# A change to a kernel

A Trainium2 kernel in raw Bass. Each change is traced through the code before it is run; then its result is given, and at the end why.

## The inputs

From the reference program:

~~~python
D_MODEL = 1024
BATCH = 1
SEQ = 512
DEPTH = 2
N_META = 16
CHUNK = 128
Q_BLOCK = 128
CONV_W = 256
CONV_K = 3
RET_HEADS = 4
RET_DK = 64
RET_DV = 64
MLA_HEADS = 8
MLA_NOPE = 64
MLA_ROPE = 32
MLA_V = 64
MLA_QK = MLA_NOPE + MLA_ROPE
Q_LORA = 256
KV_LORA = 128
MIX_OUT = CONV_W + RET_HEADS * RET_DV + MLA_HEADS * MLA_V
D_FF = 4 * D_MODEL
ROPE_BASE = 10000.0
NORM_EPS = 1e-6
IN_SIZES = (CONV_W, CONV_W, CONV_W,
            RET_HEADS * RET_DK, RET_HEADS * RET_DK, RET_HEADS * RET_DV, RET_HEADS * RET_DV,
            Q_LORA, KV_LORA, MLA_ROPE)
D_IN = sum(IN_SIZES)
kernel_name = "hymba_conv_retention_mla_hybrid"
_drawn_inputs = setup_inputs
def setup_inputs(seed: int = 0) -> dict:
    key = jax.random.key(seed)
    ks = jax.random.split(key, 16)
    nrm = jax.random.normal
    def gain(k, shape):
        return 1.0 + 0.02 * nrm(k, shape, jnp.float32)
    return {
        "x": nrm(ks[0], (BATCH, SEQ, D_MODEL), jnp.float32),
        "meta_tokens": nrm(ks[1], (N_META, D_MODEL), jnp.float32),
        "attn_norm_g": gain(ks[2], (DEPTH, D_MODEL)),
        "w_in": nrm(ks[3], (DEPTH, D_MODEL, D_IN), jnp.float32) * D_MODEL ** -0.5,
        "conv_w": nrm(ks[4], (DEPTH, CONV_K, CONV_W), jnp.float32) * CONV_K ** -0.5,
        "ret_gn_g": gain(ks[5], (DEPTH, RET_HEADS, RET_DV)),
        "q_norm_g": gain(ks[6], (DEPTH, Q_LORA)),
        "w_uq": nrm(ks[7], (DEPTH, Q_LORA, MLA_HEADS * MLA_QK), jnp.float32) * Q_LORA ** -0.5,
        "kv_norm_g": gain(ks[8], (DEPTH, KV_LORA)),
        "w_ukv": nrm(ks[9], (DEPTH, KV_LORA, MLA_HEADS * (MLA_NOPE + MLA_V)), jnp.float32) * KV_LORA ** -0.5,
        "q_head_norm_g": gain(ks[10], (DEPTH, MLA_QK)),
        "k_head_norm_g": gain(ks[11], (DEPTH, MLA_QK)),
        "w_out": nrm(ks[12], (DEPTH, MIX_OUT, D_MODEL), jnp.float32) * MIX_OUT ** -0.5,
        "mlp_norm_g": gain(ks[13], (DEPTH, D_MODEL)),
        "w_mlp_in": nrm(ks[14], (DEPTH, D_MODEL, D_FF), jnp.float32) * D_MODEL ** -0.5,
        "w_mlp_out": nrm(ks[15], (DEPTH, D_FF, D_MODEL), jnp.float32) * D_FF ** -0.5,
    }
def setup_inputs(seed=0):
    import zlib
    import numpy as np
    out = dict(_drawn_inputs(seed))
    spreads = {}
    factors = {'ret_gn_g': 7.842,
     'q_norm_g': 8.0,
     'kv_norm_g': 8.0,
     'q_head_norm_g': 8.0,
     'k_head_norm_g': 8.0}
    for name, (base, spread) in spreads.items():
        noise = np.random.default_rng([zlib.crc32(name.encode()), seed]).standard_normal(out[name].shape)
        drawn = base * np.exp(spread * noise) if base else spread * noise
        out[name] = __import__('jax').numpy.asarray(drawn.astype(out[name].dtype))
    for name, factor in factors.items():
        out[name] = (out[name] * factor).astype(out[name].dtype)
    return out
~~~

## The kernel

This version passes the check below. Parts that the changes do not touch are left out, as marked.

~~~python
from contextlib import ExitStack
import concourse.bass as bass
from concourse import mybir
F32 = mybir.dt.float32
F32R = mybir.dt.float32r
BF16 = mybir.dt.bfloat16
ALU = mybir.AluOpType
ACT = mybir.ActivationFunctionType
AX = mybir.AxisListType.X
P = 128
DEPTH, D, SEQ, META = 2, 1024, 512, 16
T = META + SEQ
TH = T // 2
KT = D // P
EPS = 1e-6
CONV_W = 256
RH, RD = 4, 64
NH, NOPE, ROPE, DV = 8, 64, 32, 64
QK = NOPE + ROPE
HG = NH // 2
Q_LORA, KV_LORA = 256, 128
DFF = 4 * D
FG = 1024
NGRP = DFF // FG
NT = 5
OFF_B, OFF_C, OFF_H = 0, 256, 512
OFF_RQ, OFF_RK, OFF_RV, OFF_RG = 768, 1024, 1280, 1536
OFF_CQ, OFF_CKV = 1792, 2048
D_IN = 2208
TA = [(0, META)] + [(META + P * i, P) for i in range(NT - 1)]
TB = [(P * i, min(P, T - P * i)) for i in range(NT)]
N_IN, N_OUT = 18, 8
PRE_TILES = N_IN + N_OUT
GT = 16
L_TILES = PRE_TILES + GT * NGRP
PRE_HALVES = 32
L_HALVES = PRE_HALVES + GT * NGRP
PRE_BLOCKS = PRE_HALVES // 2
L_BLOCKS = L_HALVES // 2
WS = 4
SS = 2
HALVES = ([("T", n) for n in range(6)] + [("U", 0), ("U", 1)] + [("T", n) for n in range(6, 10)] + [("U", 2), ("U", 3)]
          + [("T", 10), ("T", 11)] + [("U", 4), ("U", 5)] + [("T", n) for n in range(12, PRE_TILES)])
TILE_HALF = {n: i for i, (kind, n) in enumerate(HALVES) if kind == "T"}
MLA_HALF = {n: i for i, (kind, n) in enumerate(HALVES) if kind == "U"}
SLOT = {}
# ... lines 47 to 53 left out
LOADS = {0: [4], 1: [5], 2: [6], 3: [7], 4: [8], 5: [9], 6: [10], 7: [11, 12, 13], 8: [14], 9: [15, 16, 17],
         10: [18], 11: [19], 12: [20], 13: [21, 22, 23], 14: [24], 15: [25], 16: [26], 17: [27],
         18: [28], 19: [29], 20: [30], 21: [31]}
FREED = {4: ("T", 0), 5: ("T", 1), 6: ("T", 2), 7: ("T", 3), 8: ("T", 4), 9: ("T", 5), 10: ("T", 6), 11: ("T", 7),
# ... lines 58 to 60 left out
GAPS = {n: [] for n in range(6, 15)}
# ... lines 62 to 68 left out
AUX_SEQ = [x for g in range(6, 15) for x in GAPS[g]]
AUX_BANK = {x: 4 + i % 4 for i, x in enumerate(AUX_SEQ)}
AUX_PREV = {x: (AUX_SEQ[i - 4] if i >= 4 else None) for i, x in enumerate(AUX_SEQ)}
CONSTS = {}
# ... lines 73 to 78 left out
N_CONST = _c
PARAMS = {}
# ... lines 81 to 85 left out
N_PARAM = _c
NEG = -1e30
def trunk(nc, x, meta, consts, maskneg, params, w_in, w_uq, w_ukv, w_out, w_mlp_in, w_mlp_out, out):
    with ExitStack() as ctx:
        at = [nc.sbuf_base + (-nc.sbuf_base) % 32]
        def own(name, shape, dt=F32):
            size = 4 if dt != BF16 else 2
            for s in shape[1:]:
                size *= s
            off = at[0]
            at[0] += size + (-size) % 32
            return nc.alloc_sbuf_tensor_at(name, shape, dt, offset=off), off
        def over(name, shape, off, dt=F32):
            return nc.alloc_sbuf_tensor_at(name, shape, dt, offset=off)
        def sem(name):
            return ctx.enter_context(nc.semaphore(name))
# ... lines 102 to 112 left out
        V, _ = own("V", [P, NT, NH * DV])
# ... lines 114 to 143 left out
        def over_h(name, shape):
            size = 4
            for s in shape[1:]:
                size *= s
            t = over(name, shape, hoff[0])
            hoff[0] += size + (-size) % 32
            assert hoff[0] <= hreg + 2 * KT * TB4
            return t
        SC_OFF = [0, 528, 928, 1200, 1344]
        sc = over_h("sc", [P, 2, 1360])
# ... lines 154 to 166 left out
        ps = ctx.enter_context(nc.psum_tensor("ps", [P, 8, 512], F32))
        psf = ps[:, :, :].rearrange("p b c -> p (b c)")
        def C(name, rows=P):
            o, w = CONSTS[name]
            return con[0:rows, o:o + w]
        def PAR(name, i=0, rows=P):
            o, _ = PARAMS[name]
            return par[0:rows, o + i:o + i + 1]
        def pair(b):
            return ps[:, b:b + 2, 0:TH]
        def two(ap):
            return ap.rearrange("p (a b) -> p a b", a=2)
        def s_bank(u):
            return 4 + 2 * (u % 2)
        def o_bank(tt):
            return 3 - tt % 2
        def meta_keys(u):
            if u < NH:
                return ps[0:META, u % 2, 0:META]
            return ps[0:META, s_bank(u) + 1, META:META + P]
        ident = C("ident")
        lat_sq = [sq0, tmp, acc]
# ... lines 189 to 202 left out
        xm_new, xm_hi, xm_lo, xm_sq = sem("xm_new"), sem("xm_hi"), sem("xm_lo"), sem("xm_sq")
        ms_done = sem("ms_done")
        std_new = sem("std_new")
        s_new, s_hi, s_lo = sem("s_new"), sem("s_hi"), sem("s_lo")
        tabs_new = sem("tabs_new")
        raw_new, raw_sq, raw_ms = sem("raw_new"), sem("raw_sq"), sem("raw_ms")
        lat_std, lat_new, lat_hi, lat_lo = sem("lat_std"), sem("lat_new"), sem("lat_hi"), sem("lat_lo")
        kr_tr, kr_read, kr_ss = sem("kr_tr"), sem("kr_read"), sem("kr_ss")
        u_done, u_sq, u_ss, u_std, u_read, u_tok = (sem("u_done"), sem("u_sq"), sem("u_ss"), sem("u_std"),
                                                    sem("u_read"), sem("u_tok"))
        tr_done, tr_read = sem("tr_done"), sem("tr_read")
        rq_new, rp_done, rp_read = sem("rq_new"), sem("rp_done"), sem("rp_read")
        rv_tr, rv_read = sem("rv_tr"), sem("rv_read")
        gz_new, gate_new = sem("gz_new"), sem("gate_new")
        yc_new, yc_hi, yc_lo = sem("yc_new"), sem("yc_hi"), sem("yc_lo")
        rs_done, rs_read, rs_mask, ro_done, ro_read, ro_ss, ro_std, ro_tok, ry_tr, yr_new, yr_hi, yr_lo = (
            sem(n) for n in ("rs_done", "rs_read", "rs_mask", "ro_done", "ro_read", "ro_ss", "ro_std", "ro_tok",
                             "ry_tr", "yr_new", "yr_hi", "yr_lo"))
        a_s, a_max, a_exp, a_tr, a_pt, a_ptm, a_pv, a_o, a_ytr, ya_hi, ya_lo = (
            sem(n) for n in ("a_s", "a_max", "a_exp", "a_tr", "a_pt", "a_ptm", "a_pv", "a_o", "a_ytr",
                             "ya_hi", "ya_lo"))
        fin_tr, fin_read, out_done = sem("fin_tr"), sem("fin_read"), sem("out_done")
        def settle(eng):
            eng.sem_inc(settled, 1)
        def tile_no(l, n):
            return (l + 1) * L_TILES + n + 1
        def half_no(l, i):
            return l * L_HALVES + i + 1
        W_PRIME = 2
        def grp(l, g, n, per=GT):
            return l * 0 + (l * NGRP + g) * per + n + 1
        block = ctx.enter_context(nc.Block())
        @block.sync
        def _(sp):
            sp.dma_start(con[:, :], consts).then_inc(con_in, 16)
            sp.dma_start(mneg[:, :], maskneg).then_inc(con_in, 16)
            sp.dma_start(par[:, :], params[0]).then_inc(par_in, 16)
            sp.dma_start(xmeta[0:META, :], meta).then_inc(x_in, 16)
            sp.dma_start(xin[:, :, :], x[0].rearrange("(t p) d -> p t d", p=P)).then_inc(x_in, 16)
            def load(l, j, dst, src):
                sp.wait_ge(w_lo, W_PRIME + l * L_HALVES + 2 * (j - 1))
                settle(sp)
                sp.dma_start(dst, src).then_inc(stage_in[j % SS], 16)
            def slab(j, w=256):
                return stage[:, j % SS, 0:KT * w].rearrange("p (k n) -> p k n", k=KT)
            with sp.Fori(0, DEPTH) as l:
                def win(col, w=256):
                    return w_in[l, :, col:col + w].rearrange("(k p) n -> p k n", p=P)
                def uq(c):
                    return w_uq[l, :, c * HG * QK:(c + 1) * HG * QK].rearrange("(k p) n -> p k n", p=P)
# ... lines 253 to 266 left out
                def group(g):
                    for c in range(4):
                        sp.wait_ge(w_lo, W_PRIME + l * L_HALVES + PRE_HALVES + g * GT + 2 * (c - 1))
                        settle(sp)
                        sp.dma_start(slab(c), w_mlp_in[l, :, bass.ds(g * FG + c * 256, 256)]
                                     .rearrange("(k p) n -> p k n", p=P)).then_inc(stage_in[c % SS], 16)
                    for c in range(4):
                        sp.wait_ge(w_lo, W_PRIME + l * L_HALVES + PRE_HALVES + g * GT + 2 * (c + 3))
                        settle(sp)
                        sp.dma_start(slab(c), w_mlp_out[l, bass.ds(g * FG, FG), c * 256:(c + 1) * 256]
                                     .rearrange("(k p) n -> p k n", p=P)).then_inc(stage_in[c % SS], 16)
# ... lines 278 to 289 left out
        def _(pe):
# ... lines 291 to 302 left out
            def gemm(no, slot, rh, rl, ready, order=range(KT)):
                b = 2 * (no % 2)
                for k in order:
                    if ready:
                        ready(k)
                    for w, r in ((wh, rh), (wh, rl), (wl, rh)):
                        for c in range(2):
                            last = mm(ps[:, b + c, 0:TH], w[:, slot, k * P:(k + 1) * P],
                                      r[:, k, c * TH:(c + 1) * TH],
                                      start=(k == order[0] and w is wh and r is rh),
                                      stop=(k == order[-1] and w is wl))
                return last
            def tile(l, n, rh, rl, ready=None, order=range(KT)):
                pe.wait_ge(w_lo, W_PRIME + half_no(l, TILE_HALF[n]))
                pe.wait_ge(t_read, tile_no(l, n - 2))
                gemm(n, SLOT[TILE_HALF[n]], rh, rl, ready, order).then_inc(t_done, 1)
            def mean_square(first_bank):
                for c in range(2):
                    last = mm(ps[:, first_bank + c, 0:TH], C("ones"), acc[:, c * TH:(c + 1) * TH],
                              start=True, stop=True)
                last.then_inc(ms_done, 1)
# ... lines 324 to 328 left out
                        def ready(k):
                            if kind == "first" and m == 0:
                                pe.wait_ge(xm_lo, l * KT + k + 1)
# ... lines 332 to 336 left out
                        def ready(k):
                            if m == 8:
                                pe.wait_ge(s_lo, (l * NGRP + g) * 8 + k + 1)
                        gemm(m, m % WS, yh, yl, ready).then_inc(t_done, 1)
            with pe.Fori(0, DEPTH) as l:
                def aux_free(item):
                    prev = AUX_PREV[item]
                    if prev is not None:
                        kind, i = prev
                        pe.wait_ge(u_read if kind == "u" else tr_read, l * 20 + i + 1)
# ... lines 347 to 371 left out
                def unit_transpose(u):
                    b = AUX_BANK[("tr", u)]
                    aux_free(("tr", u))
                    R = TA[u % NT][1]
                    pe.wait_ge(u_tok, l * 20 + u + 1)
                    settle(pe)
                    for h in range(HG):
                        last = nc.tensor.transpose(ps[0:QK, b, h * P:h * P + R],
                                                   qn[0:R, u % 3, h * QK:(h + 1) * QK], ident[0:R, 0:R])
                    last.then_inc(tr_done, 1)
                def gap(n):
                    for kind, i in GAPS.get(n, []):
                        (unit if kind == "u" else unit_transpose)(i)
                def swap_halves(i):
                    b = 4 + 2 * (i % 2)
                    pe.wait_ge(rq_new, l * 4 + i + 1)
                    if i >= 2:
                        pe.wait_ge(rp_read, l * 4 + i - 1)
                    for c in range(2):
                        last = mm(ps[:, b + c, 0:TH], C("perm"), rqk[:, i, c * TH:(c + 1) * TH],
                                  start=True, stop=True)
                    last.then_inc(rp_done, 1)
                for n in range(N_IN):
                    def ready(k):
                        if n == 0:
                            pe.wait_ge(xa_lo, l * KT + k + 1)
# ... lines 398 to 401 left out
                    if n == 4:
                        for i, ks in ((0, (0, 1)), (1, (2,))):
# ... lines 404 to 406 left out
                            for k in ks:
                                pe.wait_ge(raw_sq, l * 3 + k + 1)
                                for c in range(2):
                                    last = mm(ps[:, b + c, 0:TH], C("ones"),
                                              lat_sq[k][:, c * TH:(c + 1) * TH],
                                              start=(k == ks[0]), stop=(k == ks[-1]))
                            last.then_inc(raw_ms, 1)
                    if n == 5:
                        pe.wait_ge(lat_std, l * 2 + 1)
                        pe.wait_ge(raw_new, l * 4 + 4)
                        settle(pe)
                        for tt, (t0, R) in enumerate(TA):
                            last = nc.tensor.transpose(ps[0:R, 6, tt * ROPE:(tt + 1) * ROPE],
                                                       krT[96:P, t0:t0 + R], ident[96:P, 96:P])
                        last.then_inc(kr_tr, 1)
                    if n == 6:
# ... lines 423 to 432 left out
                    if n == 16:
                        pe.wait_ge(gz_new, l * 4 + 2)
                        pe.wait_ge(rp_read, l * 4 + 4)
                        for it, (t0, R) in enumerate(TB):
                            for f in range(2):
                                o = (it % 2) * 256 + f * P
                                last = nc.tensor.transpose(ps[0:R, 4 + it // 2, o:o + P],
                                                           raw[:, f, t0:t0 + R], ident)
                        last.then_inc(rv_tr, 1)
                def ret_scores(h):
                    f, r = h // 2, RD * (h % 2)
                    kk, qq = rqk[r:r + RD, 2 + f, :], rqk[r:r + RD, f, :]
                    if h == 0:
                        pe.wait_ge(rv_read, l + 1)
                        pe.wait_ge(rp_read, l * 4 + 4)
                    if h >= 1:
                        pe.wait_ge(rs_read, l * 16 + 4 * (h - 1) + 1)
                    for c in range(2):
                        last = mm(ps[:, 4 + c, 0:TH], kk[:, 0:P], qq[:, c * TH:(c + 1) * TH], start=True, stop=True)
                    last.then_inc(rs_done, 1)
                    if h >= 1:
                        pe.wait_ge(rs_read, l * 16 + 4 * (h - 1) + 2)
                    mm(ps[:, 6, 0:T - P], kk[:, P:2 * P], qq[:, P:T], start=True, stop=True).then_inc(rs_done, 1)
                    if h >= 1:
                        pe.wait_ge(rs_read, l * 16 + 4 * (h - 1) + 4)
                    o = 0
                    for j in (2, 3, 4):
                        j0, R = TB[j]
                        last = mm(ps[0:R, 7, o:o + T - j0], kk[:, j0:j0 + R], qq[:, j0:T], start=True, stop=True)
                        o += T - j0
                    last.then_inc(rs_done, 1)
                def ret_sum(h):
                    pe.wait_ge(rs_mask, l * 4 + h + 1)
                    if h == 0:
                        pe.wait_ge(t_read, tile_no(l, N_IN - 1))
                    for it, (i0, R) in enumerate(TB):
                        for jt in range(it + 1):
                            j0, K = TB[jt]
                            o = SC_OFF[jt] + i0 - j0
                            b, o2 = 2 * (h // 2) + it // 4, (it % 4) * P + (h % 2) * RD
                            last = mm(ps[0:R, b, o2:o2 + RD],
                                      sc[0:K, h % 2, o:o + R], vtok[0:K, jt, h * RD:(h + 1) * RD],
                                      start=(jt == 0), stop=(jt == it))
                    last.then_inc(ro_done, 1)
                ret_scores(0)
                ret_scores(1)
                ret_sum(0)
                ret_scores(2)
                ret_sum(1)
                ret_scores(3)
                ret_sum(2)
                def scores(u):
                    tt, h = u // NH, u % NH
                    q0, R = TA[tt]
                    L = q0 + R
                    b = s_bank(u)
                    if u < 2:
                        pe.wait_ge(rs_read, l * 16 + 16)
                    else:
                        pe.wait_ge(a_exp, l * 40 + u - 1)
                    if u == 0:
                        pe.wait_ge(tr_read, l * 20 + 20)
                    n0 = min(L, 512)
                    q = qT[0:QK, h, q0:q0 + R]
                    pieces = [(0, n0)] + ([(512, L)] if L > 512 else [])
                    d0 = q0 if tt else 0
                    for i, (c0, c1) in enumerate(pieces):
                        if i:
                            pe.wait_ge(a_ptm, l * 40 + u - 1)
                        mm(psf[0:R, b * 512 + c0:b * 512 + c1], q, kT[0:QK, h, c0:c1], start=True, stop=False)
                        m0 = max(c0, d0)
                        last = mm(psf[0:R, b * 512 + m0:b * 512 + c1], identb[0:R, 0:R],
                                  maskb[0:R, m0 - d0:c1 - d0], start=False, stop=True)
                    last.then_inc(a_s, 1)
                def p_transpose(u):
                    tt, h = u // NH, u % NH
                    R = TA[tt][1]
                    pe.wait_ge(a_exp, l * 40 + u + 1)
                    if u == 0:
                        pe.wait_ge(ro_read, l * 4 + 2)
                    if u >= 2:
                        pe.wait_ge(a_ptm, l * 40 + u - 1)
                    if tt:
                        if u >= 10:
                            pe.wait_ge(a_pt, l * 32 + u - 10 + 1)
                        for b in range(1, tt + 1):
                            nc.tensor.transpose(ps[:, u % 2, (b - 1) * P:b * P],
                                                pb[:, u % 3, META + (b - 1) * P:META + b * P], ident)
                    settle(pe)
                    nc.tensor.transpose(meta_keys(u), pb[0:R, u % 3, 0:META],
                                        ident[0:R, 0:R]).then_inc(a_tr, 1)
                def p_v(u):
                    tt, h = u // NH, u % NH
                    R = TA[tt][1]
# ... lines 527 to 529 left out
                    if u == 0:
                        pe.wait_ge(ro_read, l * 4 + 4)
                    if h == 0 and tt >= 2:
                        pe.wait_ge(ya_lo, l * NT + tt - 1)
# ... lines 534 to 541 left out
                def y_transpose(tt):
                    R = TA[tt][1]
                    pe.wait_ge(a_o, l * NT + tt + 1)
                    settle(pe)
                    for f in range(4):
                        last = nc.tensor.transpose(ps[:, o_bank(tt), f * P:f * P + R], yo[0:R, f * P:(f + 1) * P],
                                                   ident[0:R, 0:R])
                    last.then_inc(a_ytr, 1)
# ... lines 550 to 561 left out
                def ret_transpose(f):
                    pe.wait_ge(ro_tok, l + 1)
                    settle(pe)
                    for it, (t0, R) in enumerate(TB):
                        last = nc.tensor.transpose(psf[:, (4 + 2 * f) * 512 + t0:(4 + 2 * f) * 512 + t0 + R],
                                                   ort[0:R, it, f * P:(f + 1) * P], ident[0:R, 0:R])
                    last.then_inc(ry_tr, 1)
                for n in range(N_IN, PRE_TILES):
                    def ready(k):
                        if n == N_IN:
                            if k < 2:
                                pe.wait_ge(yc_lo, l * 2 + k + 1)
                            elif k < 4:
                                pe.wait_ge(yr_lo, l * 2 + k - 1)
                            elif k == 4:
                                y_transpose(NT - 1)
                                ret_transpose(0)
                                ret_transpose(1)
                                pe.wait_ge(ya_lo, l * NT + NT)
# ... lines 581 to 587 left out
            for t in range(4):
                for f in range(2):
# ... lines 590 to 595 left out
                    last.then_inc(fin_tr, 1)
        def pt_read(eng, copy, l, u):
            tt = u // NH
            eng.wait_ge(a_tr, l * 40 + u + 1)
            if u - 3 >= NH:
                eng.wait_ge(a_pv, l * 40 + u - 2)
            src, dst = ps[:, u % 2, 0:tt * P], pt[:, u % 3, 0:tt * P]
            if u > NH:
                eng.wait_ge(a_pt, l * 32 + u - 8)
            if copy is None:
                nc.vector.tensor_copy(dst, src).then_inc(a_pt, 1)
            else:
                copy(dst, src, ACT.Copy).then_inc(a_pt, 1)
        def y_hi(act, A, l, tt):
            t0, R = TA[tt]
            act.wait_ge(a_ytr, l * NT + tt + 1)
            A(yh[:, 4:8, t0:t0 + R], ps[:, o_bank(tt), :].rearrange("p (f t) -> p f t", f=4)[:, :, 0:R],
              ACT.Copy).then_inc(ya_hi, 1)
        @block.scalar
        def _(act):
            A = nc.scalar.activation
            act.wait_ge(con_in, 32)
            act.wait_ge(par_in, 16)
            def x_split(g, k, sem_new, sem_hi, value):
                act.wait_ge(sem_new, value)
                A(hh[:, k, :], xT[:, k, :], ACT.Copy, scale=PAR(g, k)).then_inc(sem_hi, 1)
            for k in range(KT):
                x_split("attn_g", k, xa_new, xa_hi, k + 1)
            def source(i):
                st = stage[:, (i // 2) % SS, :]
                h = i % 2
                if HALVES[i] == ("T", 2):
                    return st[:, 0:KT * 160].rearrange("p (k n) -> p k n", k=KT)[:, :, 0:P], KT
                if HALVES[i] == ("T", 3):
                    return st[:, 0:KT * 160].rearrange("p (k n) -> p k n", k=KT)[:, :, 32:160], KT
                if HALVES[i][0] == "T":
                    return st.rearrange("p (k n) -> p k n", k=KT)[:, :, h * P:(h + 1) * P], KT
                w = HG * QK if HALVES[i][1] < 4 else 512
                return st[:, h * w:(h + 1) * w], w
            def hi(l, i):
# ... lines 636 to 641 left out
                else:
# ... lines 643 to 645 left out
                    else:
                        act.wait_ge(u_done, l * 20 + n + 1)
                A(dst, src, ACT.Copy).then_inc(w_hi, 1)
            def mlp_hi(l, g, m, freed):
                j = m // 2
                act.wait_ge(stage_in[j % SS], 16 * (l * (L_BLOCKS // 2) + PRE_BLOCKS // 2 + g * 4 + j // 2 + 1))
                act.wait_ge(t_done, freed)
                A(wh[:, m % WS, :].rearrange("p (k n) -> p k n", k=KT),
                  stage[:, j % SS, :].rearrange("p (k n) -> p k n", k=KT)[:, :, (m % 2) * P:(m % 2 + 1) * P],
                  ACT.Copy).then_inc(w_hi, 1)
            def root(value):
                act.wait_ge(ms_done, value)
                A(two(tmp[:, :]), pair(4), ACT.Sqrt, bias=C("eps"), scale=1.0 / D).then_inc(std_new, 1)
            def group(l, g, kind):
                for m in range(GT):
# ... lines 661 to 665 left out
                    if m < 8:
                        act.wait_ge(s_new, (l * NGRP + g) * 8 + m + 1)
                        A(yh[:, m, :], ts[:, m % 2, :], ACT.Copy).then_inc(s_hi, 1)
                    elif kind == "last":
                        if m == 8:
                            act.wait_ge(par_in, 16 * (l + 2))
                        x_split("attn_g", m - 8, xa_new, xa_hi, (l + 1) * KT + m - 7)
            with act.Fori(0, DEPTH) as l:
                def unit(u):
                    b = AUX_BANK[("u", u)]
                    c, tt = u // NT % 2, u % NT
                    R = TA[tt][1]
# ... lines 678 to 692 left out
                def unit_root(u):
                    tt = u % NT
                    R = TA[tt][1]
                    act.wait_ge(u_ss, l * 20 + u + 1)
                    if u < 10:
                        A(ust[0:R, u, :], uss[0:R, u % 3, :], ACT.Sqrt, bias=C("eps_q", R),
                          scale=1.0).then_inc(u_std, 1)
                    else:
                        A(ust[0:R, u, :], uss[0:R, u % 3, :], ACT.Sqrt, bias=small[0:R, 8 + tt:9 + tt],
                          scale=1.0 / QK).then_inc(u_std, 1)
                def unit_read(u):
                    b = AUX_BANK[("tr", u)]
                    c, tt = u // NT % 2, u % NT
                    t0, R = TA[tt]
                    act.wait_ge(tr_done, l * 20 + u + 1)
                    dst, g = (qT, "qh_g") if u < 10 else (kT, "kh_g")
                    A(dst[0:QK, c * HG:(c + 1) * HG, t0:t0 + R],
                      ps[0:QK, b, :].rearrange("p (h t) -> p h t", h=HG)[:, :, 0:R], ACT.Copy,
                      scale=PAR(g, 0, QK)).then_inc(tr_read, 1)
                def conv_hi(f):
                    act.wait_ge(yc_new, l * 2 + f + 1)
                    A(yh[:, f, :], btile[f][:, :], ACT.Copy).then_inc(yc_hi, 1)
                for i in range(4):
                    hi(l, i)
                for n in range(N_IN - 1):
# ... lines 718 to 725 left out
                    if n == 4:
                        for i in LOADS[n]:
                            hi(l, i)
                        for i, (b, s, d) in enumerate(((6, Q_LORA, tmp), (4, KV_LORA, sq0))):
                            act.wait_ge(raw_ms, l * 2 + 2)
                            A(two(d[:, :]), pair(b), ACT.Sqrt, bias=C("eps"), scale=1.0 / s).then_inc(lat_std, 1)
                        for k in range(3):
                            act.wait_ge(lat_new, l * 3 + k + 1)
                            A(ch[:, k, :], [raw[:, 0, :], raw[:, 1, :], ckv[:, :]][k], ACT.Copy).then_inc(lat_hi, 1)
                    items = GAPS.get(n, [])
                    for kind, i in items:
# ... lines 737 to 739 left out
                    for i in us[:2]:
                        unit(i)
                    for j, i in enumerate(us):
                        unit_root(i)
                        if j == 0 and len(us) == 3:
                            unit(us[2])
                    if n == 16:
                        conv_hi(0)
                    if n == 15:
                        for f in range(2):
                            act.wait_ge(gz_new, l * 4 + 3 + f)
                            A(gate[:, f, :], gate[:, f, :], ACT.Silu).then_inc(gate_new, 1)
                    if n != 4:
                        for i in LOADS[n]:
                            hi(l, i)
                for h in range(RH):
                    if h >= 2:
                        act.wait_ge(ro_done, l * 4 + h - 1)
                    act.wait_ge(rs_done, l * 12 + 3 * h + 1)
                    A(two(sc[:, h % 2, 0:T]), pair(4), ACT.Copy).then_inc(rs_read, 1)
                    act.wait_ge(rs_done, l * 12 + 3 * h + 2)
                    A(sc[:, h % 2, T:T + 400], ps[:, 6, 0:400], ACT.Copy).then_inc(rs_read, 1)
                    act.wait_ge(rs_done, l * 12 + 3 * h + 3)
                    A(sc[:, h % 2, 928:928 + 416], ps[:, 7, 0:416], ACT.Copy).then_inc(rs_read, 1)
                    A(sc[0:META, h % 2, 1344:1360], ps[0:META, 7, 416:432], ACT.Copy).then_inc(rs_read, 1)
                    if h == 0:
                        conv_hi(1)
                        for i in LOADS[N_IN - 1]:
                            hi(l, i)
                for u in range(40):
                    tt, h = u // NH, u % NH
                    q0, R = TA[tt]
                    L = q0 + R
                    b = s_bank(u)
                    act.wait_ge(a_max, l * 40 + u + 1)
                    if u >= 3:
                        act.wait_ge(a_tr, l * 40 + u - 2)
                    A(pb[0:R, u % 3, 0:L], psf[0:R, b * 512:b * 512 + L], ACT.Exp,
                      bias=nmax[0:R, u:u + 1], accum_out=esum[0:R, u:u + 1]).then_inc(a_exp, 1)
                    if u - 1 >= NH and (u - 1) % 2 == 1:
# ... lines 780 to 782 left out
                pt_read(act, A, l, 39)
                act.wait_ge(ro_ss, l + 1)
                A(small[:, 32:52], small[:, 52:72], ACT.Sqrt, bias=C("eps"), scale=1.0 / RD).then_inc(ro_std, 1)
                y_hi(act, A, l, NT - 1)
                for f in range(2):
                    act.wait_ge(yr_new, l * 2 + f + 1)
                    A(yh[:, 2 + f, :], gate[:, f, :], ACT.Copy).then_inc(yr_hi, 1)
                for n in range(N_IN, PRE_TILES):
                    x_split("mlp_g", n - N_IN, xm_new, xm_hi, l * KT + n - N_IN + 1)
# ... lines 792 to 800 left out
            for i in range(1, 8, 2):
                act.wait_ge(fin_tr, i + 1)
                t, f = i // 2, i % 2
                act.wait_ge(fin_read, i)
                A(xout[:, t, f * 512:(f + 1) * 512], ps[:, i % 4, :], ACT.Copy).then_inc(fin_read, 1)
        @block.vector
        def _(dve):
            TT = nc.vector.tensor_tensor
            TS = nc.vector.tensor_scalar
            STT = nc.vector.scalar_tensor_tensor
# ... lines 811 to 819 left out
            def x_low(g, k, sem_hi, sem_lo, value):
                dve.wait_ge(sem_hi, value)
                STT(hl[:, k, :], xT[:, k, :], PAR(g, k), hh[:, k, :].bitcast(F32), ALU.mult,
                    ALU.subtract).then_inc(sem_lo, 1)
            for k in range(KT):
                b = 2 * (k % 2)
                dve.wait_ge(xt_done, k + 1)
                copy(xT[:, k, 0:META], ps[:, b + 1, 0:META])
                copy(xT[:, k, META:T], ps[:, b, :]).then_inc(xt_read, 1)
                drain()
                dve.sem_inc(xa_new, 1)
# ... lines 831 to 833 left out
            def source(i):
                st = stage[:, (i // 2) % SS, :]
                h = i % 2
                if HALVES[i] == ("T", 2):
                    return st[:, 0:KT * 160].rearrange("p (k n) -> p k n", k=KT)[:, :, 0:P], KT
                if HALVES[i] == ("T", 3):
                    return st[:, 0:KT * 160].rearrange("p (k n) -> p k n", k=KT)[:, :, 32:160], KT
                if HALVES[i][0] == "T":
                    return st.rearrange("p (k n) -> p k n", k=KT)[:, :, h * P:(h + 1) * P], KT
                w = HG * QK if HALVES[i][1] < 4 else 512
                return st[:, h * w:(h + 1) * w], w
            def low(l, i):
                dve.wait_ge(w_hi, half_no(l, i))
                src, n = source(i)
                s = SLOT[i]
                if n == KT:
                    h, o = (w[:, s, :].rearrange("p (k n) -> p k n", k=KT) for w in (wh, wl))
                else:
                    h, o = (w[:, s, 0:n] for w in (wh, wl))
                TT(o, src, h.bitcast(F32), ALU.subtract).then_inc(w_lo, 1)
            def mlp_low(l, g, m):
                dve.wait_ge(w_hi, l * L_HALVES + PRE_HALVES + g * GT + m + 1)
                h, o = (w[:, m % WS, :].rearrange("p (k n) -> p k n", k=KT) for w in (wh, wl))
                src = stage[:, (m // 2) % SS, :].rearrange("p (k n) -> p k n", k=KT)
                TT(o, src[:, :, (m % 2) * P:(m % 2 + 1) * P], h.bitcast(F32), ALU.subtract).then_inc(w_lo, 1)
            def invert(value):
                dve.wait_ge(std_new, value)
                nc.vector.reciprocal(rstd[:, :], tmp[:, :])
                drain()
            def x_add(k, no, value, done):
                dve.wait_ge(t_done, value)
                TT(two(xT[:, k, :]), pair(2 * (no % 2)), two(xT[:, k, :]), ALU.add).then_inc(t_read, 1)
                drain()
                if done is not None:
                    dve.sem_inc(done, 1)
            def group(l, g, kind):
                for m in range(GT):
                    value = (l + 1) * L_TILES + PRE_TILES + g * GT + m + 1
                    if m < 8:
                        if kind == "first" and m == 0:
                            invert(2 * l + 2)
                        dve.wait_ge(t_done, value)
                        TT(two(tb[:, m % 2, :]), pair(2 * (m % 2)), two(rstd[:, :]), ALU.mult).then_inc(t_read, 1)
                        drain()
                        STT(ts[:, m % 2, :], tb[:, m % 2, :], 0.0, tb[:, m % 2, :], ALU.max,
# ... lines 879 to 890 left out
            with dve.Fori(0, DEPTH) as l:
                def unit_sum(u):
                    R = TA[u % NT][1]
                    w = QK if u < 10 else NOPE
                    dve.wait_ge(u_sq, l * 20 + u + 1)
                    if u >= 3:
                        dve.wait_ge(u_std, l * 20 + u - 2)
                    nc.vector.tensor_reduce(
                        uss[0:R, u % 3, :], [sq0, sq1][u % 2][0:R, 0:HG * w].rearrange("p (h d) -> p h d", h=HG),
                        AX, ALU.add).then_inc(u_ss, 1)
                def unit_norm(u):
                    b = AUX_BANK[("u", u)]
                    tt = u % NT
                    R = TA[tt][1]
# ... lines 905 to 911 left out
                    if u < 10:
# ... lines 913 to 915 left out
                        HR = ROPE // 2
                        tc, tsn = (rt[0:R, i, :].rearrange("p (h d) -> p h d", h=HG) for i in range(2))
                        def tab(i, a, c):
                            return tabs[0:R, i, tt, a:c].unsqueeze(1).broadcast_to([R, HG, c - a])
# ... lines 920 to 931 left out
                def scaled(n, dst, rows=slice(0, P)):
                    dve.wait_ge(t_done, tile_no(l, n))
                    b = 2 * (n % 2)
                    return TT(two(dst), ps[rows, b:b + 2, 0:TH], two(rstd[rows, :]), ALU.mult)
                def rope(i):
                    dve.wait_ge(rp_done, l * 4 + i + 1)
                    TT(two(tmp[:, :]), pair(4 + 2 * (i % 2)), two(C("rope_s")), ALU.mult)
                    TT(rqk[:, i, :], rqk[:, i, :], C("rope_c"), ALU.mult)
                    drain()
                    TT(rqk[:, i, :], rqk[:, i, :], tmp[:, :], ALU.add)
                    drain()
                    dve.sem_inc(rp_read, 1)
                def conv_out(f):
                    TT(btile[f][:, :], btile[f][:, :], cacc[f][:, :], ALU.mult).then_inc(yc_new, 1)
                def conv_low(f):
                    dve.wait_ge(yc_hi, l * 2 + f + 1)
                    TT(yl[:, f, :], btile[f][:, :], yh[:, f, :].bitcast(F32), ALU.subtract).then_inc(yc_lo, 1)
                def freed():
                    drain()
                    dve.sem_inc(t_read, 1)
                def rope_tables():
                    for i, (g, t) in enumerate((("qrope_g", "tok_c"), ("qrope_g", "tok_s"), ("krope_g", "tok_c"),
# ... lines 954 to 959 left out
                        else:
                            HR = ROPE // 2
# ... lines 962 to 969 left out
                for n in range(N_IN - 1):
# ... lines 971 to 1024 left out
                    if n == 5:
# ... lines 1026 to 1032 left out
                        HR = ROPE // 2
# ... lines 1034 to 1054 left out
                    if n == 16:
# ... lines 1056 to 1062 left out
                        drain()
                        dve.sem_inc(rv_read, 1)
                    if n == 16:
                        conv_out(0)
# ... lines 1067 to 1071 left out
                def heads(ap, r, a, b, pair_no):
                    return ap[0:r, a:b, :].rearrange("p t (h d) -> p t h d", h=RH)[:, :, 2 * pair_no:2 * pair_no + 2, :]
                squares = (pt, sc[:, 0, 0:1024].rearrange("p (a c) -> p a c", a=2))
                parts = ((P, 0, NT - 1), (TB[-1][1], NT - 1, NT))
                def ret_out(c):
                    dve.wait_ge(ro_done, l * 4 + 2 * c + 2)
                    o = CONSTS["g_out"][0]
                    decay = con[:, o:o + NT * RH].rearrange("p (t h) -> p t h", t=NT)
                    for i, (r, a, b) in enumerate(parts):
                        TT(heads(ort, r, a, b, c),
                           ps[0:r, 2 * c + i, 0:(b - a) * P].rearrange("p (t h d) -> p t h d", h=2, d=RD),
                           decay[0:r, a:b, 2 * c:2 * c + 2].unsqueeze(3).broadcast_to([r, b - a, 2, RD]),
                           ALU.mult).then_inc(ro_read, 1)
                    drain()
                def ret_squares(c):
                    for i, (r, a, b) in enumerate(parts):
                        sq = squares[c][0:r, i, 0:(b - a) * P].rearrange("p (t h d) -> p t h d", h=2, d=RD)
                        TT(sq, heads(ort, r, a, b, c), heads(ort, r, a, b, c), ALU.mult)
                    drain()
                    ss = small[:, 52:72].rearrange("p (t h) -> p t h", t=NT)
                    for i, (r, a, b) in enumerate(parts):
                        sq = squares[c][0:r, i, 0:(b - a) * P].rearrange("p (t h d) -> p t h d", h=2, d=RD)
                        nc.vector.tensor_reduce(ss[0:r, a:b, 2 * c:2 * c + 2], sq, AX, ALU.add)
                def ret_mask(h):
                    dve.wait_ge(rs_read, l * 16 + 4 * h + 4)
                    for j, (t0, R) in enumerate(TB):
                        o = SC_OFF[j]
                        TT(sc[0:R, h % 2, o:o + R], sc[0:R, h % 2, o:o + R], C("keep", R)[:, 0:R], ALU.mult)
                    drain()
                    dve.sem_inc(rs_mask, 1)
                scaled(N_IN - 1, btile[1][:, :])
                freed()
                conv_out(1)
                ret_mask(0)
                for i in LOADS[N_IN - 1]:
                    low(l, i)
                conv_low(1)
                ret_mask(1)
                ret_mask(2)
                ret_out(0)
                ret_squares(0)
                ret_mask(3)
                def biggest(u):
                    tt = u // NH
                    q0, R = TA[tt]
                    b = s_bank(u)
                    dve.wait_ge(a_s, l * 40 + u + 1)
                    nc.vector.tensor_reduce(nmax[0:R, u:u + 1], psf[0:R, b * 512:b * 512 + q0 + R], AX, ALU.max,
                                            negate=True).then_inc(a_max, 1)
                def ptm_read(u):
                    R = TA[u // NH][1]
                    dve.wait_ge(a_tr, l * 40 + u + 1)
                    if u >= 2:
                        dve.wait_ge(a_pv, l * 40 + u - 1)
                    copy(ptm[0:META, u % 2, 0:R], meta_keys(u)).then_inc(a_ptm, 1)
                def normalised(tt):
                    R = TA[tt][1]
                    dve.wait_ge(a_pv, l * 40 + tt * NH + NH)
                    nc.vector.reciprocal(esum[0:R, tt * NH:(tt + 1) * NH], esum[0:R, tt * NH:(tt + 1) * NH])
                    drain()
                    if tt:
                        dve.wait_ge(a_ytr, l * NT + tt)
                    TT(yo[0:R, :].rearrange("p (h d) -> p h d", h=NH),
                       ps[0:R, o_bank(tt), :].rearrange("p (h d) -> p h d", h=NH),
                       esum[0:R, tt * NH:(tt + 1) * NH].unsqueeze(2).broadcast_to([R, NH, DV]),
                       ALU.mult).then_inc(a_o, 1)
                def y_low(tt):
                    t0, R = TA[tt]
                    dve.wait_ge(ya_hi, l * NT + tt + 1)
                    TT(yl[:, 4:8, t0:t0 + R], ps[:, o_bank(tt), :].rearrange("p (f t) -> p f t", f=4)[:, :, 0:R],
                       yh[:, 4:8, t0:t0 + R].bitcast(F32), ALU.subtract).then_inc(ya_lo, 1)
                def ret_norm():
                    dve.wait_ge(ro_std, l + 1)
                    nc.vector.reciprocal(small[:, 32:52], small[:, 32:52])
                    drain()
                    scale = small[:, 32:52].rearrange("p (t h) -> p t h", t=NT)
                    for r, a, b in parts:
                        o = ort[0:r, a:b, :].rearrange("p t (h d) -> p t h d", h=RH)
                        TT(o, o, scale[0:r, a:b, :].unsqueeze(3).broadcast_to([r, b - a, RH, RD]), ALU.mult)
                    drain()
                    dve.sem_inc(ro_tok, 1)
                def ret_gate(f):
                    dve.wait_ge(gate_new, l * 2 + 2)
                    dve.wait_ge(ry_tr, l * 2 + f + 1)
                    o = (4 + 2 * f) * 512
                    STT(gate[:, f, :], psf[:, o:o + T], PAR("ret_g", f), gate[:, f, :], ALU.mult,
                        ALU.mult).then_inc(yr_new, 1)
                def ret_low(f):
                    dve.wait_ge(yr_hi, l * 2 + f + 1)
                    TT(yl[:, 2 + f, :], gate[:, f, :], yh[:, 2 + f, :].bitcast(F32), ALU.subtract).then_inc(yr_lo, 1)
                biggest(0)
                biggest(1)
# ... lines 1164 to 1202 left out
            for i in range(0, 8, 2):
                dve.wait_ge(fin_tr, i + 1)
                if i:
                    dve.wait_ge(fin_read, i)
                copy(xout[:, i // 2, 0:512], ps[:, i % 4, :]).then_inc(fin_read, 1)
        @block.gpsimd
        def _(pool):
# ... lines 1210 to 1231 left out
    def put(name, a):
        o, w = CONSTS[name]
        c[:, o:o + w] = a
# ... lines 1235 to 1239 left out
    def angles(dim):
        inv = f(1.0) / (f(10000.0) ** (np.arange(0, dim, 2, dtype=f) / f(dim)))
        ang = np.arange(T, dtype=f)[:, None] * inv[None, :]
        return np.cos(ang).astype(f), np.sin(ang).astype(f)
# ... lines 1244 to 1249 left out
    for t, (t0, n) in enumerate(TA):
# ... lines 1251 to 1262 left out
def kernel(x, meta_tokens, attn_norm_g, w_in, conv_w, ret_gn_g, q_norm_g, w_uq, kv_norm_g, w_ukv,
# ... lines 1264 to 1269 left out
    def put(name, a):
        o, w = PARAMS[name]
        par[:DEPTH, :a.shape[1], o:o + w] = a
# ... lines 1273 to 1287 left out
    args = [nc.dram_tensor(n, a.shape, mybir.dt.from_np(a.dtype), kind="ExternalInput").ap()
            for n, a in arrays.items()]
    out = nc.dram_tensor("out_dram", (1, SEQ, D), F32, kind="ExternalOutput").ap()
# ... lines 1291 to 1293 left out
~~~

## The check

Each version is built for the chip and then run in the instruction-level simulator with its race detector on. The run must end, and the outputs must be finite and agree with the reference within bounds. A version can fail by a data race, a semaphore race, a deadlock, NaN or inf, wrong values, a read of memory that it has not written, or a refusal by the build. The simulator fills memory that was never written with NaN and refuses most reads of bytes that still belong to an earlier tile.

## Change 1, to the kernel above

~~~diff
--- before.py
+++ after.py
@@ -215,8 +215,8 @@
         rv_tr, rv_read = sem("rv_tr"), sem("rv_read")
         gz_new, gate_new = sem("gz_new"), sem("gate_new")
         yc_new, yc_hi, yc_lo = sem("yc_new"), sem("yc_hi"), sem("yc_lo")
-        rs_done, rs_read, rs_mask, ro_done, ro_read, ro_ss, ro_std, ro_tok, ry_tr, yr_new, yr_hi, yr_lo = (
-            sem(n) for n in ("rs_done", "rs_read", "rs_mask", "ro_done", "ro_read", "ro_ss", "ro_std", "ro_tok",
+        rs_done, rs_read, rs_diag, ro_done, ro_read, ro_ss, ro_std, ro_tok, ry_tr, yr_new, yr_hi, yr_lo = (
+            sem(n) for n in ("rs_done", "rs_read", "rs_diag", "ro_done", "ro_read", "ro_ss", "ro_std", "ro_tok",
                              "ry_tr", "yr_new", "yr_hi", "yr_lo"))
         a_s, a_max, a_exp, a_tr, a_pt, a_ptm, a_pv, a_o, a_ytr, ya_hi, ya_lo = (
             sem(n) for n in ("a_s", "a_max", "a_exp", "a_tr", "a_pt", "a_ptm", "a_pv", "a_o", "a_ytr",
@@ -446,15 +446,15 @@
                         pe.wait_ge(rv_read, l + 1)
                         pe.wait_ge(rp_read, l * 4 + 4)
                     if h >= 1:
-                        pe.wait_ge(rs_read, l * 16 + 4 * (h - 1) + 1)
+                        pe.wait_ge(rs_read, l * 8 + 2 * h - 1)
                     for c in range(2):
                         last = mm(ps[:, 4 + c, 0:TH], kk[:, 0:P], qq[:, c * TH:(c + 1) * TH], start=True, stop=True)
                     last.then_inc(rs_done, 1)
                     if h >= 1:
-                        pe.wait_ge(rs_read, l * 16 + 4 * (h - 1) + 2)
+                        pe.wait_ge(rs_read, l * 8 + 2 * h)
                     mm(ps[:, 6, 0:T - P], kk[:, P:2 * P], qq[:, P:T], start=True, stop=True).then_inc(rs_done, 1)
                     if h >= 1:
-                        pe.wait_ge(rs_read, l * 16 + 4 * (h - 1) + 4)
+                        pe.wait_ge(rs_diag, l * 28 + 7 * h)
                     o = 0
                     for j in (2, 3, 4):
                         j0, R = TB[j]
@@ -462,7 +462,8 @@
                         o += T - j0
                     last.then_inc(rs_done, 1)
                 def ret_sum(h):
-                    pe.wait_ge(rs_mask, l * 4 + h + 1)
+                    pe.wait_ge(rs_read, l * 8 + 2 * h + 2)
+                    pe.wait_ge(rs_diag, l * 28 + 7 * h + 7)
                     if h == 0:
                         pe.wait_ge(t_read, tile_no(l, N_IN - 1))
                     for it, (i0, R) in enumerate(TB):
@@ -487,7 +488,8 @@
                     L = q0 + R
                     b = s_bank(u)
                     if u < 2:
-                        pe.wait_ge(rs_read, l * 16 + 16)
+                        pe.wait_ge(rs_read, l * 8 + 8)
+                        pe.wait_ge(rs_diag, l * 28 + 28)
                     else:
                         pe.wait_ge(a_exp, l * 40 + u - 1)
                     if u == 0:
@@ -758,10 +760,7 @@
                     act.wait_ge(rs_done, l * 12 + 3 * h + 1)
                     A(two(sc[:, h % 2, 0:T]), pair(4), ACT.Copy).then_inc(rs_read, 1)
                     act.wait_ge(rs_done, l * 12 + 3 * h + 2)
-                    A(sc[:, h % 2, T:T + 400], ps[:, 6, 0:400], ACT.Copy).then_inc(rs_read, 1)
-                    act.wait_ge(rs_done, l * 12 + 3 * h + 3)
-                    A(sc[:, h % 2, 928:928 + 416], ps[:, 7, 0:416], ACT.Copy).then_inc(rs_read, 1)
-                    A(sc[0:META, h % 2, 1344:1360], ps[0:META, 7, 416:432], ACT.Copy).then_inc(rs_read, 1)
+                    A(sc[:, h % 2, T:SC_OFF[2]], ps[:, 6, 0:T - P], ACT.Copy).then_inc(rs_read, 1)
                     if h == 0:
                         conv_hi(1)
                         for i in LOADS[N_IN - 1]:
@@ -1092,25 +1091,31 @@
                     for i, (r, a, b) in enumerate(parts):
                         sq = squares[c][0:r, i, 0:(b - a) * P].rearrange("p (t h d) -> p t h d", h=2, d=RD)
                         nc.vector.tensor_reduce(ss[0:r, a:b, 2 * c:2 * c + 2], sq, AX, ALU.add)
-                def ret_mask(h):
-                    dve.wait_ge(rs_read, l * 16 + 4 * h + 4)
-                    for j, (t0, R) in enumerate(TB):
-                        o = SC_OFF[j]
-                        TT(sc[0:R, h % 2, o:o + R], sc[0:R, h % 2, o:o + R], C("keep", R)[:, 0:R], ALU.mult)
-                    drain()
-                    dve.sem_inc(rs_mask, 1)
+                def ret_diag(h):
+                    for j in (0, 1):
+                        dve.wait_ge(rs_read, l * 8 + 2 * h + j + 1)
+                        s = sc[:, h % 2, SC_OFF[j]:SC_OFF[j] + P]
+                        TT(s, s, C("keep"), ALU.mult).then_inc(rs_diag, 1)
+                    dve.wait_ge(rs_done, l * 12 + 3 * h + 3)
+                    for j in (2, 3, 4):
+                        R = TB[j][1]
+                        o, n, c = SC_OFF[j], T - TB[j][0], SC_OFF[j] - SC_OFF[2]
+                        TT(sc[0:R, h % 2, o:o + R], ps[0:R, 7, c:c + R], C("keep", R)[:, 0:R],
+                           ALU.mult).then_inc(rs_diag, 1)
+                        if n > R:
+                            copy(sc[:, h % 2, o + R:o + n], ps[:, 7, c + R:c + n]).then_inc(rs_diag, 1)
                 scaled(N_IN - 1, btile[1][:, :])
                 freed()
                 conv_out(1)
-                ret_mask(0)
+                ret_diag(0)
                 for i in LOADS[N_IN - 1]:
                     low(l, i)
                 conv_low(1)
-                ret_mask(1)
-                ret_mask(2)
+                ret_diag(1)
+                ret_diag(2)
                 ret_out(0)
                 ret_squares(0)
-                ret_mask(3)
+                ret_diag(3)
                 def biggest(u):
                     tt = u // NH
                     q0, R = TA[tt]
~~~

### Trace

1. The hunks in order, without judgement.
- Semaphores: `rs_mask` is renamed `rs_diag`.
- PE `ret_scores`: bank 4/5 and bank 6 reuse waits become `rs_read` at `l * 8 + 2 * h - 1` and `l * 8 + 2 * h`. Bank 7 reuse waits `rs_diag` at `l * 28 + 7 * h`.
- PE `ret_sum`: waits on `rs_read` and `rs_diag` instead of `rs_mask`.
- PE `scores`, u < 2: waits `rs_read` 8 and `rs_diag` 28 per layer.
- ACT: two bank 7 copies and the wait on the third `rs_done` go. The bank 6 copy is respelled.
- DVE: `ret_mask` becomes `ret_diag`, which reads `sc` and bank 7, writes `sc` and increments `rs_diag`. Its four calls keep their places.

2. Shapes. TB is (0,128), (128,128), (256,128), (384,128), (512,16) and T = 528. The lengths T - j0 are 528, 400, 272, 144 and 16, which give SC_OFF 0, 528, 928, 1200, 1344 and an end of 1360. `sc[:, h % 2, T:SC_OFF[2]]` is 528:928, 400 columns, and `ps[:, 6, 0:T - P]` is 400. PE's `o` in bank 7 takes 0, 272, 416, and `c = SC_OFF[j] - SC_OFF[2]` gives 0, 272, 416. They agree.

3. Does `ret_diag` cover every byte that ACT used to write?
- j=2: TT into 928:1056 and copy into 1056:1200 from bank columns 128:272.
- j=3: TT into 1200:1328 and copy into 1328:1344 from 400:416.
- j=4: TT on 16 rows into 1344:1360 from 416:432; n = R = 16, so no copy.

The full-row copies occur only where PE wrote 128 rows. Nothing in bank 7 rows 16:128, columns 416:432 is read. `ret_sum` for jt=4 reads K = 16 rows only, at offset 1344. No unwritten memory is met.

4. The `rs_diag` count per head is two for j=0,1, two for j=2, two for j=3 and one for j=4, which is 7. Four heads give 28. `ret_sum(h)` waits 28l + 7h + 7, and `ret_scores(h)` waits 28l + 7h, which is the end of head h-1. First trip: `ret_scores(1)` waits 7. Last trip in layer 1: `ret_scores(3)` waits 49, `ret_sum(3)` waits 56, and `scores` waits 56. All increments come from one engine, whose queue the Trainium skill describes as strict FIFO, so no wait can be met by another engine's increments.

5. `rs_read` now rises by 2 per head, 8 per layer. Bank 4/5 reuse needs the first read of head h-1: 2(h-1)+1 = 2h-1. Bank 6 needs 2(h-1)+2 = 2h. `ret_diag(h)` waits 2h+1 for j=0 and 2h+2 for j=1. `scores` waits 8(l+1). Every printed user has been rescaled, and no printed line still names `rs_mask`.

6. Bank conflicts: can PE overwrite bank 7 while DVE reads it? DVE waits `rs_done` at 12l + 3h + 3, attached to the last matmul of the j loop. The next write to bank 7 follows `pe.wait_ge(rs_diag, l * 28 + 7 * h)`. While DVE reads bank 7, PE may write banks 4, 5 and 6 and ACT may read those, all different banks. `ret_sum` outputs are in banks 0 to 3. `scores(1)` uses banks 6 and 7 and follows `rs_diag` 28. Separate banks plus these waits leave no overlap.

7. `sc` reuse: may DVE write half h % 2 while PE still reads head h-2 from it? DVE has no wait on `ro_done` in `ret_diag`. For h=2 it first waits `rs_read` 5, which ACT posts on completing the copy of head 2, and ACT issued that copy after `act.wait_ge(ro_done, l * 4 + h - 1)`, value 1, the end of `ret_sum(0)`. So the j=2..4 writes are behind that read through ACT. In the other direction, ACT's head-2 copy over DVE's masked head-0 columns is behind `ro_done` 1, and `ret_sum(0)` waited `rs_diag` 7.

8. DVE against DVE. The in-place TT at 0:128 and the one at 528:656 follow ACT's posts. Inside one `ret_diag` the seven outputs are disjoint, and no instruction reads another's output, so the removed `drain()` leaves no adjacent read after write. ACT may be writing 528:928 while DVE masks 0:128; those are disjoint. `ret_squares(1)` writes `sc[:, 0, 0:1024]` after `ret_out(1)`, which waits `ro_done` 4, behind `ret_sum(2)` and `rs_diag` 21. The neighbours `low`, `conv_low` and `ret_out(0)` touch `wl`, `yl`, banks 0 and 1, and `ort`.

9. `sc` sits in the `over_h` region, and its columns 928 onward now get their first write from DVE. Earlier users of that region on PE are the `N_IN` gemms. They precede the retention matmuls in PE program order, and matmuls complete in order according to the Trainium skill, so the `rs_done` wait covers them. ACT's copies relied on that same semaphore. Lines defining the region are left out.

10. Removed ACT waits. `conv_hi(1)` and `hi(l, 27)` now run after `rs_done` 2 instead of 3. `conv_hi` keeps its `yc_new` wait, and `conv_out(1)` precedes `ret_diag(0)` on DVE. The body of `hi` is partly left out, but half 27 concerns a weight slot, which the third score matmul (on `rqk`) does not read. Later ACT Exp waits `a_max`, posted by `biggest` after `ret_diag(3)`.

11. Deadlock by hand.
- PE `ret_scores(0)` runs freely; ACT copies twice; DVE `ret_diag(0)` needs `rs_done` 3 and `rs_read` 2, both available, and posts 7.
- DVE `low(27)` needs ACT's `hi`, which follows ACT's two copies.
- PE `ret_scores(1)` finishes, then `ret_sum(0)` gives `ro_done` 1. `ret_diag(1)` posts 14.
- `ret_scores(2)` finishes and `ret_diag(2)` posts 21. `ret_sum(1)` gives `ro_done` 2, which frees `ret_out(0)` on DVE and head 3 on ACT.
- `ret_scores(3)` needs `rs_diag` 21, posted before `ret_out(0)`. `ret_diag(3)` then needs `rs_done` 12 and `rs_read` 8 and posts 28.

No cycle appears.

12. Operands. The TT has one PSUM input and one SBUF input with an SBUF output, and the copy reads PSUM; VectorE may do both, since only a second PSUM tensor input is forbidden. All start at partition 0 and are fp32. `C("keep")` is now taken at full width, so it must be 128 columns wide; the entry in `CONSTS` is left out. The old `[:, 0:R]` with R = 128 shows at least 128 columns, and a causal block mask of 128 keys by 128 queries fits exactly. `copy` already takes PSUM sources and `.then_inc` elsewhere.

13. Values. Off-diagonal scores are copied unchanged and diagonal blocks are multiplied by `keep` once each, as before. The arithmetic is the same.

14. Weighing: no fault is found. The riskiest access is DVE's new write of `sc[:, h % 2, 928:1360]` without its own `ro_done` wait. It is closed by `dve.wait_ge(rs_read, l * 8 + 2 * h + j + 1)` behind ACT's `ro_done` wait. The remaining doubt is the unseen width of `keep` and any unseen user of the rescaled `rs_read`. The forecast is a pass.

Verdict before the run: it passes the check (chance of passing: 90 in 100).

### Result

The version passed the check.

## Why change 1 passed

A near version failed with a data race:

~~~text
PsumBankConflict: PSUM bank conflict (core 0): DVE READ(ps) and the earlier Activation READ(ps) both use PSUM bank 4, partitions 0-31, and nothing orders them: the earlier instruction is Activation instruction #118 and engine DVE is only synchronized with Activation instructions through #117.
Prior Instruction I-6503 : ACT Activation wait:S[rs_done]>=R[Activation_tmp_6500] out=[dt.float32@sc_90_set+128:[[2720, 128], [1, 136]]] in=[dt.float32@ps_set+2176:[[4096, 128], [1, 136]], 0, 1, 0] func=ActivationFunctionType.Copy  update:S[rs_read]++1
[cut]
~~~

From that version to this one (the hunks that bear on the fault; 3 others are left out):

~~~diff
--- before.py
+++ after.py
@@ -761,15 +758,8 @@
                     if h >= 2:
                         act.wait_ge(ro_done, l * 4 + h - 1)
-                    s = sc[:, h % 2, :]
                     act.wait_ge(rs_done, l * 12 + 3 * h + 1)
-                    A(s[:, P:TH], ps[:, 4, P:TH], ACT.Copy).then_inc(rs_read, 1)
-                    A(s[:, TH:T], ps[:, 5, 0:TH], ACT.Copy).then_inc(rs_read, 1)
+                    A(two(sc[:, h % 2, 0:T]), pair(4), ACT.Copy).then_inc(rs_read, 1)
                     act.wait_ge(rs_done, l * 12 + 3 * h + 2)
-                    A(s[:, SC_OFF[1] + P:SC_OFF[2]], ps[:, 6, P:T - P], ACT.Copy).then_inc(rs_read, 1)
-                    act.wait_ge(rs_done, l * 12 + 3 * h + 3)
-                    for j in (2, 3):
-                        o = SC_OFF[j] - SC_OFF[2]
-                        A(s[:, SC_OFF[j] + P:SC_OFF[j + 1]], ps[:, 7, o + P:o + SC_OFF[j + 1] - SC_OFF[j]],
-                          ACT.Copy).then_inc(rs_read, 1)
+                    A(sc[:, h % 2, T:SC_OFF[2]], ps[:, 6, 0:T - P], ACT.Copy).then_inc(rs_read, 1)
                     if h == 0:
                         conv_hi(1)
@@ -1103,11 +1093,16 @@
                         nc.vector.tensor_reduce(ss[0:r, a:b, 2 * c:2 * c + 2], sq, AX, ALU.add)
                 def ret_diag(h):
-                    if h >= 2:
-                        dve.wait_ge(ro_done, l * 4 + h - 1)
-                    for j, (t0, R) in enumerate(TB):
-                        dve.wait_ge(rs_done, l * 12 + 3 * h + min(j, 2) + 1)
-                        b, c = (4, 0) if j == 0 else (6, 0) if j == 1 else (7, SC_OFF[j] - SC_OFF[2])
-                        TT(sc[0:R, h % 2, SC_OFF[j]:SC_OFF[j] + R], ps[0:R, b, c:c + R], C("keep", R)[:, 0:R],
+                    for j in (0, 1):
+                        dve.wait_ge(rs_read, l * 8 + 2 * h + j + 1)
+                        s = sc[:, h % 2, SC_OFF[j]:SC_OFF[j] + P]
+                        TT(s, s, C("keep"), ALU.mult).then_inc(rs_diag, 1)
+                    dve.wait_ge(rs_done, l * 12 + 3 * h + 3)
+                    for j in (2, 3, 4):
+                        R = TB[j][1]
+                        o, n, c = SC_OFF[j], T - TB[j][0], SC_OFF[j] - SC_OFF[2]
+                        TT(sc[0:R, h % 2, o:o + R], ps[0:R, 7, c:c + R], C("keep", R)[:, 0:R],
                            ALU.mult).then_inc(rs_diag, 1)
+                        if n > R:
+                            copy(sc[:, h % 2, o + R:o + n], ps[:, 7, c + R:c + n]).then_inc(rs_diag, 1)
                 scaled(N_IN - 1, btile[1][:, :])
                 freed()
~~~

The easiest break is ACT and DVE reading one PSUM bank of scores at once. The near version did that. ACT ran `A(s[:, P:TH], ps[:, 4, P:TH], ACT.Copy)` while DVE's TT read `ps[0:R, b, c:c + R]` with b = 4. Both waited only on PE's semaphores, `rs_done` and for h >= 2 `ro_done`, and neither waited on the other. The message names this pair: its input offset 2176 is 4 × 512 + 128, 136 columns long, an Activation read of bank 4, against a DVE read. The columns differ, but the bank and quadrant are the same. Banks 6 and 7 were shared in the same way (likely conflicts too; no message names them).

This version gives each bank one reader. ACT alone reads `pair(4)` and `ps[:, 6, 0:T - P]`. DVE takes blocks 0 and 1 from `sc`, after `dve.wait_ge(rs_read, l * 8 + 2 * h + j + 1)`, and alone reads bank 7, after `rs_done` l·12 + 3h + 3. For h >= 1, PE refills bank 7 only after `rs_diag` l·28 + 7h.

The deciding rule is in the message and in the Trainium skill's PSUM page: two engines must not touch one bank and quadrant together, reads against reads included. In the original kernel ACT was the only reader of the retention scores in banks 4 to 7.

On a chip. No chip run of this version is shown, and a pass in the simulator leaves that open.

The trace in hindsight. Step 6 decided it: DVE on bank 7, ACT on banks 4 to 6, with PE held by `rs_diag`. Steps 4 and 5 recount correctly: 7 per head and 28 per layer, 2 and 8 for `rs_read`.

Step 11 is false in "PE `ret_scores(0)` runs freely": for h = 0 it waits `rv_read` at l + 1 and `rp_read` at l * 4 + 4. The conclusion stands.

Step 6 is also false in "`scores(1)` uses banks 6 and 7": for u = 1, `TA[0]` gives L = 16, so it writes only columns 0:16 of bank 6. Its wait on `rs_diag` 28 is as stated, so the step's conclusion stands.

Step 9 rests on left-out region lines, step 10 on the partly left-out `hi`, and step 8 on the unprinted calls of `ret_out(1)` and `ret_squares(1)`. The pass settles, in the simulator, the width of `keep` and any unseen user of the rescaled `rs_read`.

To carry over. When part of a PSUM evacuation moves from ScalarE to VectorE, list which engine reads each bank and quadrant: two unordered readers conflict even on disjoint columns, so give each bank one reader or put a semaphore wait between the two.
